# A change to a kernel

A Trainium2 kernel in raw Bass. Each change is traced through the code before it is run; then its result is given, and at the end why.

## The inputs

From the reference program:

~~~python
D_MODEL = 2048
BATCH = 1
SEQ = 512
DEPTH = 1
CTX_LEN = 256
GRID_W = 64
W_CONV = 1024
CONV_K = 3
SSM_H = 16
SSM_P = 64
W_SSM = 1024
SSM_G = W_SSM // SSM_H
W_FFT = 1024
FFT_GROUPS = 4
FFT_GW = W_FFT // FFT_GROUPS
N_BRANCH = 3
RMS_EPS = 1e-6
U_OFF = 4 * W_CONV
IN_WIDTH = 4 * W_CONV + 2 * W_SSM + 2 * W_FFT + N_BRANCH * D_MODEL
kernel_name = "hybrid_conv_s5_fnet_parallel_dit_block"
_drawn_inputs = setup_inputs
def setup_inputs(seed: int = 0) -> dict:
    key = jax.random.key(seed)
    ks = jax.random.split(key, 26)
    f32 = jnp.float32
    nrm = lambda k, shape, std: jax.random.normal(k, shape, f32) * std
    inp = {}
    inp['x'] = nrm(ks[0], (BATCH, SEQ, D_MODEL), 1.0)
    inp['c'] = nrm(ks[1], (BATCH, D_MODEL), 1.0)
    inp['ctx'] = nrm(ks[2], (BATCH, CTX_LEN, D_MODEL), 1.0)
    inp['c_ctx'] = nrm(ks[3], (D_MODEL,), 1.0)
    inp['w_ada'] = nrm(ks[4], (DEPTH, D_MODEL, 3 * D_MODEL), 0.5 * D_MODEL ** -0.5)
    inp['b_ada'] = nrm(ks[5], (DEPTH, 3 * D_MODEL), 0.01)
    inp['g_pre'] = 1.0 + nrm(ks[6], (DEPTH, D_MODEL), 0.02)
    inp['g_post'] = 1.0 + nrm(ks[7], (DEPTH, D_MODEL), 0.02)
    inp['w_in'] = nrm(ks[8], (DEPTH, D_MODEL, IN_WIDTH), D_MODEL ** -0.5)
    inp['conv_w'] = nrm(ks[9], (DEPTH, CONV_K, W_CONV), CONV_K ** -0.5)
    inp['ssm_lam_re'] = -0.5 + nrm(ks[10], (DEPTH, 2, SSM_G, SSM_P), 0.01)
    inp['ssm_lam_im'] = (math.pi * jnp.arange(SSM_P, dtype=f32)
                         + nrm(ks[11], (DEPTH, 2, SSM_G, SSM_P), 0.01))
    inp['ssm_log_dt'] = jax.random.uniform(ks[12], (DEPTH, 2, SSM_G), f32,
                                           minval=math.log(1e-3), maxval=math.log(1e-1))
    inp['ssm_b_re'] = nrm(ks[13], (DEPTH, 2, SSM_G, SSM_P, SSM_H), (2 * SSM_H) ** -0.5)
    inp['ssm_b_im'] = nrm(ks[14], (DEPTH, 2, SSM_G, SSM_P, SSM_H), (2 * SSM_H) ** -0.5)
    inp['ssm_c_re'] = nrm(ks[15], (DEPTH, 2, SSM_G, SSM_H, SSM_P), SSM_P ** -0.5)
    inp['ssm_c_im'] = nrm(ks[16], (DEPTH, 2, SSM_G, SSM_H, SSM_P), SSM_P ** -0.5)
    inp['ssm_d'] = nrm(ks[17], (DEPTH, W_SSM), 1.0)
    inp['glu_wa'] = nrm(ks[18], (DEPTH, W_SSM, W_SSM), W_SSM ** -0.5)
    inp['glu_wb'] = nrm(ks[19], (DEPTH, W_SSM, W_SSM), W_SSM ** -0.5)
    inp['fourier_w'] = nrm(ks[20], (DEPTH, W_FFT, W_FFT), W_FFT ** -0.5)
    inp['proj_a'] = nrm(ks[21], (DEPTH, W_CONV, D_MODEL), W_CONV ** -0.5)
    inp['proj_b'] = nrm(ks[22], (DEPTH, W_SSM, D_MODEL), W_SSM ** -0.5)
    inp['proj_c'] = nrm(ks[23], (DEPTH, W_FFT, D_MODEL), W_FFT ** -0.5)
    inp['w_out'] = nrm(ks[24], (DEPTH, D_MODEL, D_MODEL), D_MODEL ** -0.5)
    return inp
def setup_inputs(seed=0):
    import zlib
    import numpy as np
    out = dict(_drawn_inputs(seed))
    spreads = {}
    factors = {'ctx': 64.0,
     'c_ctx': 64.0,
     'b_ada': 4.727,
     'g_pre': 5.057,
     'g_post': 67.201,
     'ssm_lam_re': 64.0,
     'ssm_lam_im': 37.824,
     'ssm_log_dt': 44.936,
     'ssm_b_re': 55.168,
     'ssm_b_im': 54.864,
     'ssm_c_re': 54.632,
     'ssm_c_im': 52.896,
     'ssm_d': 4.103,
     'glu_wa': 3.598,
     'glu_wb': 5.848,
     'proj_b': 3.57,
     'fourier_w': 2.997,
     'proj_c': 2.998}
    for name, (base, spread) in spreads.items():
        noise = np.random.default_rng([zlib.crc32(name.encode()), seed]).standard_normal(out[name].shape)
        drawn = base * np.exp(spread * noise) if base else spread * noise
        out[name] = __import__('jax').numpy.asarray(drawn.astype(out[name].dtype))
    for name, factor in factors.items():
        out[name] = (out[name] * factor).astype(out[name].dtype)
    return out
~~~

## The kernel

This version passes the check below. Parts that the changes do not touch are left out, as marked.

~~~python
import math
import numpy as np
import concourse.bass as bass
from concourse import mybir
F32 = mybir.dt.float32
F32R = mybir.dt.float32r
I32 = mybir.dt.int32
ALU = mybir.AluOpType
ACT = mybir.ActivationFunctionType
D = 2048
T = 512
TC = 256
GRID = 64
W = 1024
H, P, G = 16, 64, 64
# ... lines 16 to 19 left out
L = 8
NC, NX = TC // L, T // L
NQ = NC + NX
TU = TC + T
GB = 128 // H
NB = G // GB
PB = GB // 2
COL = dict(xa=0, ba=W, ca=2 * W, za=3 * W, u=4 * W, zb=5 * W, f=6 * W, zc=7 * W, gl=8 * W)
NSLOT = 4
TAB = 2 * (L + 1) * 2 * GB + 2 * 2 * GB * H
GC = 256
UNIT = 8
V_BADA, V_GPRE, V_CONV, V_C, V_CC, V_END = 0, 32, 48, 72, 88, 104
class Count:
    def __init__(self, eng, sem):
        self.eng, self.sem, self.n, self.added = eng, sem, 0, 0
    def add(self, ins):
        ins.then_inc(self.sem, 1)
# ... lines 38 to 40 left out
    def wait(self, n=None):
        self.eng.wait_ge(self.sem, self.n if n is None else n)
# ... lines 43 to 59 stand in the diff
            b_re, b_im, c_re, c_im, ssm_d, glu_wa, glu_wb, fourier_w, proj_a, proj_b, proj_c, w_out,
            dft_w, dft_t, out):
# ... lines 62 to 66 left out
    def at(name, shape, off, dt=F32):
        n = int(np.prod(shape[1:])) * 4
        assert off + n <= top, (name, off, n, top)
        return nc.alloc_sbuf_tensor_at(name, shape, dt, offset=off)
# ... lines 71 to 73 left out
        def __call__(self, name, shape, dt=F32):
# ... lines 75 to 79 left out
    ident = keep("ident", [128, 128])
# ... lines 81 to 85 left out
    dtab = keep("dtab", [128, G])
    wslot_at = keep.p
    wslot = keep("wslot", [128, NSLOT, UNIT * 128])
    hx_at = keep.p
    wlo = at("wlo", [128, NSLOT, UNIT * 128], wslot_at, F32R)
# ... lines 91 to 93 left out
    whi = keep("whi", [128, 2, UNIT * 128], F32R)
# ... lines 95 to 99 left out
    PWr = r("PWr", [128, 7, 64])
    PWi = r("PWi", [128, 7, 64])
    R8 = r("R8", [128, 64])
    tab_at = r.p
    tab = r("tab", [128, TAB])
# ... lines 105 to 111 stand in the diff
    Cp = r("Cp", [128, 2, GB, (L + 1) * H])
    VT = r("VT", [128, 2, GB, 128])
    Z = at("Z", [128, 2, 2, PB, NQ], r.p - 2 * GB * 128 * 4)
    M = r("M", [128, GB, 128])
    Tl = r("Tl", [16, GB, 15 * H])
    U = r("U", [128, GB, NQ])
    S = r("S", [128, 2, 2, PB, NQ])
    PH = r("PH", [128, 2, 2, PB, NQ])
# ... lines 120 to 130 stand in the diff
    hcl_at = r.p
    hcl = r("hcl", [128, KD, TC], F32R)
# ... lines 133 to 194 left out
    y_dram = nc.dram_tensor("y_dram", (128, NB * T), F32, kind="Internal").ap()
    ss = nc.alloc_psum_tensor("ss", [128, 4, 512], F32)
    ac = nc.alloc_psum_tensor("ac", [128, 4, 512], F32)
    sem = nc.alloc_semaphore
    ada_in, u_out, gw_in = ([sem(f"{name}{i}") for i in range(n)]
                            for name, n in (("ada_in", 4), ("u_out", 2), ("gw_in", 4)))
    w_in_s = [sem(f"w_in{i}") for i in range(NSLOT)]
    ac_free = [sem(f"ac_free{i}") for i in range(4)]
    dve_s, act_s, pool_s = (sem(name) for name in ("dve_steps", "act_steps", "pool_steps"))
    vec_in, x_in, ssm_in, b_in, ada_used, w_used, id_done, vec_ps, vec_cp = map(
        sem, "vec_in x_in ssm_in b_in ada_used w_used id_done vec_ps vec_cp".split())
    sg_done, cs_done, row_cp, col_ps, col_cp, zn_done, p0_ps, p0_cp, brw_done = map(
        sem, "sg_done cs_done row_cp col_ps col_cp zn_done p0_ps p0_cp brw_done".split())
    pw_tab, bb_done, var_done, rt_done, rs_done, y_done, h_ps, h_done, ac_done = map(
# ... lines 209 to 218 stand in the diff
        sem, "ml_done o_free gate_used gate_out a_done m_done ge_in ge_th gl_sig".split())
    gl_done, pw_done, p_cp, p_ps, dft_in, zc_sig, gb_ps, gg_done, gp_in = map(
        sem, "gl_done pw_done p_cp p_ps dft_in zc_sig gb_ps gg_done gp_in".split())
    sq_done, o_done, xr_in, out_s, gpr_ps = map(
        sem, "sq_done o_done xr_in out_s gpr_ps".split())
# ... lines 224 to 235 left out
    U0, A0 = [0], [0]
# ... lines 237 to 244 left out
    def unit(k, i, j):
        per = len(stream[k][1](0)) if k < 8 else 8
        return i * per + (U0[k] + j), (U0[k] + j) % NSLOT, \
            i * (per * 16 // NSLOT) + ((U0[k] + j) // NSLOT + 1) * 16
# ... lines 249 to 251 left out
    def _(sp):
        for rr, src in ((V_BADA, b_ada[0:1, 0:2 * D]), (V_GPRE, g_pre[0:1, :]), (V_CONV, conv_w),
                        (V_C, c[0:1, :]), (V_CC, c_ctx.rearrange("(a n) -> a n", a=1))):
# ... lines 255 to 267 left out
        for i, src in enumerate((lam_re, lam_im)):
            sp.dma_start(lam[:, i, :], src[0].rearrange("d g p -> (d g) p")).then_inc(ssm_in, 16)
# ... lines 270 to 278 left out
        for n in range(4, 32):
            ada_unit(n)
            if n in EXTRAS:
                dst, src, done = others.pop(0)
                sp.dma_start(dst, src).then_inc(done, 16)
        assert not others
        def gate_loads(br, i, j):
            if j == 0 and (br or not isinstance(i, int)):
                col = i * GC + (br * 4 - 1) * GC
                if not isinstance(col, int):
                    sp.compute_val(col * 4)
                sp.wait_ge(gate_used, i * KD + br * 4 * KD)
                sp.dma_start(gate_dram[:, bass.ds(i * GC + (br * 4 - 1) * GC, GC)], gacc[:, :]).then_inc(gate_out, 16)
# ... lines 292 to 299 stand in the diff
                    sp.compute_val((i * GC + (2 * D + br * 4 * GC)) * 4)
                if br or not isinstance(i, int) or r > 3:
# ... lines 302 to 305 left out
        def u_store(i, j):
            if not isinstance(i, int):
                sp.compute_val((i * 2 + j) * (TU * 4))
            sp.wait_ge(ac_free[2 * j], i + 1)
            sp.dma_start(u_dram[:, bass.ds((i * 2 + j) * TU, TU)], uS[:, j, :]).then_inc(u_out[j], 16)
# ... lines 311 to 334 stand in the diff
        for src in (Ar[:, :, :], Ai[:, :, :]):
            for e in range(L + 1):
                sp.dma_start(tab_dram.rearrange("p (b n) -> p b n", n=TAB)[:, :, at_:at_ + 16],
                             src[:, e, :].rearrange("p (b n) -> p b n", n=16)).then_inc(tab_out, 16)
                at_ += 16
        for src in (B1, C1):
            sp.dma_start(tab_dram.rearrange("p (b n) -> p b n", n=TAB)[:, :, at_:at_ + 256],
                         src[:, :, :].rearrange("p (b c) h -> p b (c h)", c=16)).then_inc(tab_out, 16)
            at_ += 256
# ... lines 344 to 351 stand in the diff
                    cc = (ii * m + jj) * 128 + col
                    if not isinstance(cc, int):
                        sp.compute_val(cc * 4)
                    if not isinstance(u, int) or u >= NSLOT:
                        sp.wait_ge(w_used, u - (NSLOT - 1))
                    cc = (ii * m + jj) * 128 + col
                    sp.dma_start(wslot[:, s, :].rearrange("p (k c) -> p k c", k=UNIT),
                                 mat[row:row + 1024, bass.ds(cc, 128)]
                                 .rearrange("(k p) c -> p k c", p=128)).then_inc(w_in_s[s], 16)
                    if k == 0 and j % 2 and not (isinstance(i, int) and i == 0):
                        u_store(i - 1, j // 2)
                    if k == 1 and j == 1 and isinstance(i, int) and i == 0:
                        u_store(KW // 2 - 1, 0)
                        u_store(KW // 2 - 1, 1)
                        sp.wait_ge(tab_out, 16 * TAB_STORES)
                        for q in range(2):
                            sp.wait_ge(u_out[q], 8 * NB)
                        sp.wait_ge(w_used, U0[1])
                        tab_load(0)
# ... lines 371 to 383 stand in the diff
                sp.dma_start(fw_dram[r0 + 129:r0 + FGW, :].rearrange("r (a c) -> a r c", a=2),
                             fourier_w[r0 + 129:r0 + FGW, :].rearrange("r (a c) -> a r c", a=2)[:, ::-1, :])\
                    .then_inc(fw_out, 16)
            if k == 5:
                sp.wait_ge(fw_out, 32 * FG)
                sp.wait_ge(w_used, U0[5])
                sp.dma_start(dftw[:, :, :], dft_w.rearrange("(k p) c -> p k c", p=128)).then_inc(dft_in, 16)
                sp.dma_start(dftt[:, :, :, :], dft_t.rearrange("a (k p) c -> p a k c", p=128)).then_inc(dft_in, 16)
        for cb in range(4):
            for j in range(8):
                u = U0[-1] + cb * 8 + j
                sp.wait_ge(w_used, u - (NSLOT - 1))
# ... lines 396 to 398 left out
                if cb == 0 and j == 3:
                    sp.wait_ge(w_used, U0[-1])
# ... lines 401 to 413 left out
    def _(pool):
        st = Count(pool, pool_s)
# ... lines 416 to 424 left out
        def lo(k, i, j):
            u, s, _ = unit(k, i, j)
# ... lines 427 to 467 stand in the diff
        pe.wait_ge(id_done, 1)
        pe.wait_ge(vec_in, 96)
        tr(ss[:, 0, 0:V_END], vrow[:, :], ident[0:V_END, 0:V_END])
        tr(ss[:, 1, 0:G], drow[:, :, :].rearrange("n l h -> n (l h)"), ident[0:G, 0:G]).then_inc(vec_ps, 1)
# ... lines 472 to 512 left out
        for k in range(KD):
# ... lines 514 to 518 left out
            for t in range(CT):
                last = tr(ss[:, b + 1, t * 128:(t + 1) * 128], cn[:, t, k * 128:(k + 1) * 128], ident[:, :])
            last.then_inc(h_ps, 1)
# ... lines 522 to 528 stand in the diff
                pe.wait_ge(ac_free[bank], i * (ACCS[k] // 4) + ((A0[k] + a) // 4 + mix))
            for v in range(nu):
                u, s, arrived = unit(k, i, j + v)
                h = (U0[k] + j + v) % 2
                pe.wait_ge(w_hi, u + 1)
                for q in range(UNIT):
                    w = whi[:, h, q * 128:(q + 1) * 128]
                    xh, xl = rhs(v * UNIT + q)
                    mm(ac[:, bank, :], w, xh, start=(v == 0 and q == 0), stop=False)
                    mm(ac[:, bank, :], w, xl, start=False, stop=False)
                pe.wait_ge(w_lo, u + 1)
                for q in range(UNIT):
# ... lines 541 to 546 stand in the diff
                    n = i * 4 + a
                    if a >= 4 or not isinstance(n, int) or n >= 4:
                        pe.wait_ge(ac_free[a], i)
                for v in range(2):
                    u, s, _ = unit(0, i, 2 * j + v)
                    pe.wait_ge(w_hi, u + 1)
                    for q in range(UNIT):
                        n = v * UNIT + q
                        if isinstance(i, int) and i == 0 and j == 0:
                            pe.wait_ge(h_done, n + 1)
                            pe.wait_ge(hc_done, n + 1)
# ... lines 558 to 563 left out
                    pe.wait_ge(w_lo, u + 1)
                    for q in range(UNIT):
                        n = v * UNIT + q
                        w = wlo[:, s, q * 128:(q + 1) * 128]
                        f = dict(start=False, stop=(n == KD - 1))
                        mm(ac[:, 2 * j, :], w, hxh[:, n, :], **f)
# ... lines 570 to 581 stand in the diff
            product(1, b, 2, 2, 1, xs_of)
            pe.wait_ge(u_in, b * (16 * L) + 16 * L)
            for d in range(2):
                pe.wait_ge(vt_cp, 2 * b + 1 + d)
                for g in range(GB):
                    last = mm(ss[:, 2 * d + g // 4, (g % 4) * NQ:(g % 4 + 1) * NQ], VT[:, d, g, :], U[:, g, :],
                              start=True, stop=True)
                last.then_inc(s_ps, 1)
# ... lines 590 to 600 stand in the diff
            pe.wait_ge(t_add, b + 1)
# ... lines 602 to 613 stand in the diff
                    product(k, i, 3 * j, 2, 2 * j, xs_of)
                    if j == 0:
                        pe.wait_ge(*ready)
                    product(k, i, 3 * j + 2, 1, 2 * j + 1, ba_of)
# ... lines 618 to 668 left out
        for cb in range(4):
# ... lines 670 to 672 left out
            for j in range(8):
                u, s, _ = unit(8, cb, j)
# ... lines 675 to 705 left out
    def _(act):
        st = Count(act, act_s)
        a = nc.scalar.activation
        cp = lambda o, i, scale=1.0: nc.scalar.activation(o, i, ACT.Copy, scale=scale)
# ... lines 710 to 725 left out
        for h in range(H):
            for ri in range(2):
                pr = slice(64 * ri, 64 * ri + 64)
# ... lines 729 to 742 left out
        def hi(k, i, j):
            u, s, arrived = unit(k, i, j)
            if k or j > 1 or not isinstance(i, int) or i:
                act.wait_ge(w_used, u - 1)
            act.wait_ge(w_in_s[s], arrived)
            cp(whi[:, (U0[k] + j) % 2, :], wslot[:, s, :]).then_inc(w_hi, 1)
        for k in range(KD):
            act.wait_ge(ht_done, k + 1)
            cp(hxh[:, k, :], htmp[:, k % 3, 0:T])
            cp(hch[:, k, :], htmp[:, k % 3, T:TU]).then_inc(hh_done, 1)
# ... lines 753 to 755 left out
        def u_turn(i):
            for j in range(2):
                hi(0, i, 2 * j + 2)
                hi(0, i, 2 * j + 3)
                act.wait_ge(w_used, i * 4 + (2 * j + 2))
# ... lines 761 to 763 left out
                o = uS[:, j, :].rearrange("p (l c) -> p l c", c=NQ)
                cp(o[:, :, 0:NC], places(ac[:, 2 * j + 1, 0:TC])).then_inc(ac_free[2 * j + 1], 1)
# ... lines 766 to 783 stand in the diff
            if not first:
                act.wait_ge(x_done, b)
# ... lines 786 to 789 left out
                last.then_inc(vt_cp, 1)
            hi(1, b, 4)
# ... lines 792 to 808 stand in the diff
            act.wait_ge(k_ps, b + 1)
# ... lines 810 to 817 stand in the diff
            act.wait_ge(t_add, b + 1)
            if not first:
                act.wait_ge(y_ps, b)
# ... lines 821 to 833 stand in the diff
            if n >= 4:
                act.wait_ge(hl_done, n - 3)
            cp(hit[:, n % 4, :], Abr[:, sl(n, T)]).then_inc(hit_done, 1)
        act.wait_ge(hl_done, KW)
        def merge(k):
            def body(i):
                for j in range(4):
                    hi(k, i, 3 * j + 2)
                    hi(k, i, 3 * j + 3)
                    act.wait_ge(w_used, i * 12 + (U0[k] + 3 * j + 2))
                    if j:
                        freed(act, k, i, 2 * j - 1)
                    elif not isinstance(i, int) or i:
                        freed(act, k, i - 1, 7)
                    a(gsig[:, :], ac[:, (2 * j) % 4, :], ACT.Sigmoid).then_inc(ac_free[(2 * j) % 4], 1)
                    hi(k, i, 3 * j + 4)
                    if k == 2 and j % 2:
                        act.wait_ge(ge_in, i * 2 + (j + 1) // 2)
                        a(gtm1[:, :], gtm1[:, :], ACT.Tanh, scale=math.sqrt(2.0 / math.pi)).then_inc(ge_th, 1)
# ... lines 853 to 927 left out
    def _(dve):
        st = Count(dve, dve_s)
        v = nc.vector
        tt, ts_, stt, cpy = v.tensor_tensor, v.tensor_scalar, v.scalar_tensor_tensor, v.tensor_copy
        link = st.link
# ... lines 933 to 1007 left out
        for _ in range(3):
# ... lines 1009 to 1022 left out
        for n, dst in ((4, PWr[:, 0, :]), (5, PWi[:, 0, :]), (6, R8[:, :])):
            for s in range(2):
                pr = slice(64 * s, 64 * s + 64)
# ... lines 1026 to 1031 left out
        for n0, m in ((1, 1), (2, 2), (4, 4)):
# ... lines 1033 to 1035 left out
            ta = tq[:, 0:8 * m, :].rearrange("p (m a) h -> p m (a h)", m=m)
            tb = tq[:, 32:32 + 8 * m, :].rearrange("p (m a) h -> p m (a h)", m=m)
# ... lines 1038 to 1043 left out
        for n in range(6):
            re, im = PWr[:, n, :], PWi[:, n, :]
# ... lines 1046 to 1077 left out
        def context_lo(k):
            dve.wait_ge(hh_done, k + 1)
            tt(hcl[:, k, :], htmp[:, k % 3, T:TU], hch[:, k, :].bitcast(F32), ALU.subtract).then_inc(hc_done, 1)
        for k in range(KD):
# ... lines 1082 to 1084 left out
            if k >= 3:
                dve.wait_ge(h_done, k - 2)
                dve.wait_ge(hc_done, k - 2)
# ... lines 1088 to 1093 left out
        def powers(dst, A, e0, n, rev, b, d, T1, T2, tmp):
            shape = [128, GB, n, H]
# ... lines 1096 to 1099 left out
            if rev:
                o, tmp = o[:, :, ::-1, :], tmp[:, :, ::-1, :]
# ... lines 1102 to 1152 stand in the diff
            tt(zi, pr, si, ALU.mult)
            tt(t1[:, 0:n], pi, si, ALU.mult)
# ... lines 1155 to 1160 stand in the diff
                        q = Z[:, ri, d, l, :]
                        rr = R8[:, bass.ds(b * 8 + d * 4 + l, 1)]
# ... lines 1163 to 1173 stand in the diff
                tt(oa3, P_(0), S_(ri), ALU.mult)
                last = tt(ob3, P_(1), S_(1 - ri), ALU.mult)
            link(last)
            for ri in range(2):
                op = ALU.subtract if ri == 0 else ALU.add
                for s in range(2):
                    for d in range(2):
                        oa, ob = (t1[64 * s:64 * s + 64, (2 * ri + k) * 512 + d * 256:(2 * ri + k) * 512 + d * 256 + 256]
                                  .rearrange("p (l c) -> p l c", l=PB) for k in range(2))
# ... lines 1183 to 1193 stand in the diff
            tt(sg[:, :], sg[:, :], ac[:, 3, :], ALU.mult).then_inc(ac_free[3], 1)
# ... lines 1195 to 1227 stand in the diff
            if r == 0:
                if br or not isinstance(i, int):
# ... lines 1230 to 1235 left out
        def split(hi, lo, src=gt[:, :]):
            link(cpy(hi, src))
            return tt(lo, src, hi.bitcast(F32), ALU.subtract)
        by_place = lambda q: q.rearrange("p (c l) -> p l c", l=L)
        def gelu_in(b):
            dve.wait_ge(y_in, 16)
# ... lines 1242 to 1253 left out
        def merge(k, br):
            def body(i):
                for j in range(4):
                    o = mT[:, bass.ds(i * (4 * T) + j * T, T)]
                    lo(k, i, 3 * j + 2)
                    if br < 2:
                        for r in (0, 1):
                            gate_tile(br, i, 4 * j + r)
                    lo(k, i, 3 * j + 3)
                    if br < 2:
                        for r in (2, 3):
                            gate_tile(br, i, 4 * j + r)
                    freed(dve, k, i, 2 * j)
                    dve.wait_ge(w_used, i * 12 + (U0[k] + 3 * j + 3))
                    free = ac_free[(2 * j + 1) % 4]
                    if br and (j or not isinstance(i, int) or i):
                        dve.wait_ge(m_done, i * 4 + (16 * (br - 1) + j))
                    tt(o if br == 0 else gtm2[:, :], ac[:, (2 * j + 1) % 4, :], gsig[:, :], ALU.mult)\
                        .then_inc(free, 1)
                    lo(k, i, 3 * j + 4)
                    if br == 0 and j % 2:
                        gelu_in(i * 2 + j // 2)
                        gelu_out(i * 2 + j // 2)
                    if br:
                        freed(dve, k, i, 2 * j + 1)
                        tt(o if br == 1 else gt[:, :], o, gtm2[:, :], ALU.add).then_inc(m_done, 1)
                    if br == 2:
                        dve.wait_ge(m_done, i * 4 + (16 + j + 1))
                        n = bass.ds(i * 4 + j, 1)
# ... lines 1283 to 1289 stand in the diff
        def glu_turn(i):
            for j in range(4):
# ... lines 1292 to 1298 left out
                dve.wait_ge(w_used, i * 16 + (U0[3] + 4 * j + 4))
# ... lines 1300 to 1361 left out
        for cb in range(4):
            for j in range(2 if cb else 9, 10 if cb < 3 else 8):
                lo(8, cb, j)
            for t in range(TT):
                dve.wait_ge(sq_done, 4 * cb + t + 1)
                w = slice(cb * 512, cb * 512 + 512)
                tt(Og[:, t, w], (ac, ss)[cb % 2][:, t, :], GG[:, w], ALU.mult).then_inc(o_free, 1)
# ... lines 1369 to 1375 left out
        for t in range(TT):
            for h in range(2):
                o = Og[:, t, h * D // 2:(h + 1) * D // 2]
                stt(o, o, small[:, 52 + t:53 + t], xr[:, t, h * D // 2:(h + 1) * D // 2], ALU.mult, ALU.add)\
# ... lines 1380 to 1386 stand in the diff
         'fourier_w', 'proj_a', 'proj_b', 'proj_c', 'w_out']
def fourier_tables():
# ... lines 1389 to 1405 left out
        args.append(nc.dram_tensor(name, a.shape, mybir.dt.from_np(a.dtype), kind="ExternalInput").ap())
# ... lines 1407 to 1410 left out
~~~

## The check

Each version is built for the chip and then run in the instruction-level simulator with its race detector on. The run must end, and the outputs must be finite and agree with the reference within bounds. A version can fail by a data race, a semaphore race, a deadlock, NaN or inf, wrong values, a read of memory that it has not written, or a refusal by the build. The simulator fills memory that was never written with NaN and refuses most reads of bytes that still belong to an earlier tile.

## Change 1, to the kernel above

~~~diff
--- before.py
+++ after.py
@@ -43,17 +43,19 @@
     def link(self, ins):
         self.add(ins)
         self.wait()
-def repeat(eng, n, body, counts=(), peel=0):
+def repeat(eng, n, body, counts=(), peel=0, tail=0):
     starts = [c.n for c, _ in counts]
     for i in range(peel):
         body(i)
-    if peel < n:
-        with eng.Fori(peel, n) as i:
+    if peel < n - tail:
+        with eng.Fori(peel, n - tail) as i:
             for (c, per), s in zip(counts, starts):
                 c.n = i * per + s
             body(i)
     for (c, per), s in zip(counts, starts):
-        c.n = s + n * per
+        c.n = s + (n - tail) * per
+    for i in range(n - tail, n):
+        body(i)
 def sl(i, size):
     return bass.ds(i * size, size)
 def program(nc, x, c, ctx, c_ctx, w_ada, b_ada, g_pre, g_post, w_in, conv_w, lam_re, lam_im, log_dt,
@@ -105,7 +107,6 @@
     tAr, tAi = (tab[:, n * (L + 1) * 16:(n + 1) * (L + 1) * 16].rearrange("p (e c) -> p e c", c=16) for n in range(2))
     tB1, tC1 = (tab[:, 2 * (L + 1) * 16 + n * 256:2 * (L + 1) * 16 + (n + 1) * 256]
                 .rearrange("p (c h) -> p c h", h=H) for n in range(2))
-    ys = r("ys", [128, GB, NX])
     block_at = r.p
     V = r("V", [128, 2, GB, L * H])
     t1 = r("t1", [128, GB * (L + 1) * H * 2])
@@ -120,11 +121,15 @@
     X = r("X", [128, 2, PB, 2, NX])
     B2 = r("B2", [128, 2, GB, H])
     C2 = r("C2", [128, 2, GB, H])
-    gph = r("gph", [128, 2, 8, 32])
+    yo = r("yo", [128, T])
     xas = r("xas", [128, T])
     cv = r("cv", [128, T])
     cy = r("cy", [128, T])
     sg = r("sg", [128, T])
+    yt = r("yt", [NX, GB * 128])
+    Elo = r("Elo", [128, 2, 64, 16])
+    Ehi = r("Ehi", [128, 2, 64, NQ // 16])
+    dd = r("dd", [H, GB, H])
     hch = at("hch", [128, KD, TC], abr_at, F32R)
     htmp = at("htmp", [128, 3, TU], tab_at)
     r = Region(tab_at + 3 * TU * 4)
@@ -209,10 +214,10 @@
         sem, "pw_tab bb_done var_done rt_done rs_done y_done h_ps h_done ac_done".split())
     v_done, vt_ps, vt_cp, s_ps, s_cp, k_ps, t_cp, t_add, cp_done = map(
         sem, "v_done vt_ps vt_cp s_ps s_cp k_ps t_cp t_add cp_done".split())
-    m_in, x_done, y_ps, y_pre, ph_done, sig_done, bc2, fw_out, hc_done = map(
-        sem, "m_in x_done y_ps y_pre ph_done sig_done bc2 fw_out hc_done".split())
-    zeroed, y128_ps, mix_done, tab_out, tab_in, u_in, us_done, y_out, y_in = map(
-        sem, "zeroed y128_ps mix_done tab_out tab_in u_in us_done y_out y_in".split())
+    m_in, x_done, y_ps, sig_done, bc2, fw_out, hc_done = map(
+        sem, "m_in x_done y_ps sig_done bc2 fw_out hc_done".split())
+    zeroed, y128_ps, mix_done, tab_out, tab_in, u_in, yt_cp, yb_ps, yb_cp, y_out, y_in = map(
+        sem, "zeroed y128_ps mix_done tab_out tab_in u_in yt_cp yb_ps yb_cp y_out y_in".split())
     ht_done, hh_done, w_hi, w_lo, hit_done, hl_done, hs_done, b2_done, ba_done = map(
         sem, "ht_done hh_done w_hi w_lo hit_done hl_done hs_done b2_done ba_done".split())
     ml_done, o_free, gate_used, gate_out, a_done, m_done, ge_in, ge_th, gl_sig = map(
@@ -292,8 +297,7 @@
             if j == 0 and br == 0 and isinstance(i, int):
                 sp.wait_ge(a_done, NB)
                 y_store(NB - 1)
-                sp.wait_ge(y_out, 16 * L * NB)
-                sp.wait_ge(y_ps, NB)
+                sp.wait_ge(y_out, 16 * NB)
                 sp.dma_start(yin[:, :], y_dram[:, :]).then_inc(y_in, 16)
             for r in range(4 * j, 4 * j + 4):
                 if not isinstance(i, int):
@@ -311,24 +315,23 @@
         def tab_load(b):
             if not isinstance(b, int):
                 sp.compute_val(b * (TAB * 4))
+            if not isinstance(b, int) or b:
                 sp.wait_ge(cp_done, b)
             sp.dma_start(tab[:, :], tab_dram[:, bass.ds(b * TAB, TAB)]).then_inc(tab_in, 16)
         def u_load(b):
             for l in range(L):
                 if not isinstance(b, int):
                     sp.compute_val((b * TU + l * NQ) * 4)
+                if not isinstance(b, int) or b:
                     sp.wait_ge(y_ps, b)
-                    sp.wait_ge(us_done, b)
                 sp.dma_start(U[H * l:H * l + H, :, :],
                              u_dram.rearrange("(g h) n -> h g n", h=H)[:, :, bass.ds(b * TU + l * NQ, NQ)])\
                     .then_inc(u_in, 16)
         def y_store(b):
-            for l in range(L):
-                if not isinstance(b, int):
-                    sp.compute_val((b * T + l * NX) * 4)
-                sp.wait_ge(y_pre, b + 1)
-                sp.dma_start(y_dram.rearrange("(g h) n -> h g n", h=H)[:, :, bass.ds(b * T + l * NX, NX)],
-                             ys[H * l:H * l + H, :, :]).then_inc(y_out, 16)
+            if not isinstance(b, int):
+                sp.compute_val(b * (T * 4))
+            sp.wait_ge(yb_cp, b + 1)
+            sp.dma_start(y_dram[:, bass.ds(b * T, T)], yo[:, :]).then_inc(y_out, 16)
         sp.wait_ge(bb_done, 1)
         sp.wait_ge(p0_cp, 3)
         at_ = 0
@@ -344,8 +347,6 @@
         for k, (turns, units) in enumerate(stream):
             per = len(units(0))
             def body(i):
-                if k == 1 and not (isinstance(i, int) and i == 0):
-                    tab_load(i)
                 for j, (mat, row, col, (ii, m, jj)) in enumerate(units(i)):
                     u = i * per + (U0[k] + j)
                     s = (U0[k] + j) % NSLOT
@@ -371,13 +372,16 @@
                         u_load(0)
                     if k == 1 and j == 3 and not (isinstance(i, int) and i == 0):
                         u_load(i)
+                    if k == 1 and j == 4 and not (isinstance(i, int) and i == 0):
                         y_store(i - 1)
+                    if k == 1 and j == 5 and not (isinstance(i, int) and i == NB - 1):
+                        tab_load(i + 1)
                     if k == 5 and j == 2 and isinstance(i, int):
                         sp.wait_ge(gate_used, D // GC * KD)
                         sp.dma_start(gate_dram[:, D - GC:D], gacc[:, :]).then_inc(gate_out, 16)
                     if k in (2, 4) and j % 3 == 2:
                         gate_loads(k // 2 - 1, i, j // 3)
-            repeat(sp, turns, body, peel=(1 if k < 3 or k == 5 else 0))
+            repeat(sp, turns, body, peel=(1 if k < 3 or k == 5 else 0), tail=(1 if k == 1 else 0))
             if k in (1, 2, 3, 4):
                 r0 = (k - 1) * FGW
                 sp.dma_start(fw_dram[r0:r0 + 129, :], fourier_w[r0:r0 + 129, :]).then_inc(fw_out, 16)
@@ -427,41 +431,11 @@
             pool.wait_ge(w_hi, u + 1)
             g.tensor_tensor(wlo[:, s, :], wslot[:, s, :], whi[:, (U0[k] + j) % 2, :].bitcast(F32), ALU.subtract)\
                 .then_inc(w_lo, 1)
-        def conv_turn(b):
-            if not (isinstance(b, int) and b == 0):
-                pool.wait_ge(x_done, b)
-            re, im = (PH[:, ri].rearrange("p d l q -> p (d l) q") for ri in range(2))
-            n, lev = 1, 0
-            while n < NQ:
-                m = min(n, NQ - n)
-                pr, pi = (w[:, lev, sl(b, 8)].unsqueeze(2).to_broadcast([128, 8, m]) for w in (PWr, PWi))
-                g.tensor_tensor(re[:, :, n:n + m], re[:, :, 0:m], pr, ALU.mult)
-                g.tensor_tensor(im[:, :, n:n + m], re[:, :, 0:m], pi, ALU.mult)
-                ta = gph[:, 0, :, 0:m]
-                tb = gph[:, 1, :, 0:m]
-                g.tensor_tensor(ta, im[:, :, 0:m], pi, ALU.mult)
-                st.link(g.tensor_tensor(tb, im[:, :, 0:m], pr, ALU.mult))
-                g.tensor_tensor(re[:, :, n:n + m], re[:, :, n:n + m], ta, ALU.subtract)
-                last = g.tensor_tensor(im[:, :, n:n + m], im[:, :, n:n + m], tb, ALU.add)
-                n, lev = n + m, lev + 1
-                if n < NQ:
-                    st.link(last)
-                if lev == 5:
-                    lo(1, b, 2)
-                if lev == 6:
-                    lo(1, b, 3)
-            last.then_inc(ph_done, 1)
-            for j in range(4, 10):
-                lo(1, b, j)
         for j in range(2):
             lo(0, 0, j)
         for i in range(KW // 2):
             for j in range(2, 6):
                 lo(0, i, j)
-        pool.wait_ge(w_used, U0[1])
-        g.memset(PH[:, 0, :, :, 0:1].rearrange("p d l q -> p (d l) q"), 1.0)
-        st.link(g.memset(PH[:, 1, :, :, 0:1].rearrange("p d l q -> p (d l) q"), 0.0))
-        repeat(pool, NB, conv_turn, [(st, 13)], peel=1)
     @blk.tensor
     def _(pe):
         mm, tr = nc.tensor.matmul, nc.tensor.transpose
@@ -522,7 +496,7 @@
         xs_of = lambda q: (hxh[:, q, :], hxl[:, q, :])
         ba_of = lambda q: (bah[:, q, :], bal[:, q, :])
         b2_of = lambda q: (b2nd[:, q, 0, :], b2nd[:, q, 1, :])
-        def product(k, i, j, nu, a, rhs):
+        def product(k, i, j, nu, a, rhs, mid=None):
             bank = a % 4
             mix = MIX if k >= 6 and bank < 2 else 0
             if A0[k] + a >= 4 or not isinstance(i, int) or i:
@@ -541,6 +515,8 @@
                     last = mm(ac[:, bank, :], wlo[:, s, q * 128:(q + 1) * 128], rhs(v * UNIT + q)[0],
                               start=False, stop=(v == nu - 1 and q == UNIT - 1))
                 last.then_inc(w_used, 1)
+                if mid is not None and v == 0:
+                    mid()
         def u_turn(i):
             for j in range(2):
                 for a in (2 * j, 2 * j + 1):
@@ -570,12 +546,20 @@
                         last = mm(ac[:, 2 * j + 1, 0:TC], w, hch[:, n, :], **f)
                     last.then_inc(w_used, 1)
         repeat(pe, KW // 2, u_turn, peel=1)
+        def y_back(b):
+            pe.wait_ge(yt_cp, 1)
+            pe.wait_ge(yt_cp, b)
+            for l in range(L):
+                last = tr(ss[:, 3, l * NX:(l + 1) * NX],
+                          yt[:, l * 128:(l + 1) * 128], ident[0:NX, 0:NX])
+            last.then_inc(yb_ps, 1)
         def conv_turn(b):
-            product(1, b, 0, 2, 0, xs_of)
+            first = isinstance(b, int) and b == 0
+            product(1, b, 0, 2, 0, xs_of, mid=None if first else (lambda: y_back(b)))
             pe.wait_ge(v_done, b + 1)
-            if not (isinstance(b, int) and b == 0):
-                pe.wait_ge(y_pre, b)
             for d in range(2):
+                if d and not first:
+                    pe.wait_ge(yb_cp, b)
                 for g in range(GB):
                     last = tr(ss[:, 2 * d + g // 4, (g % 4) * 128:(g % 4 + 1) * 128], V[:, d, g, :], ident[:, :])
                 last.then_inc(vt_ps, 1)
@@ -590,11 +574,12 @@
             product(1, b, 4, 2, 2, xs_of)
             pe.wait_ge(s_cp, 2 * b + 2)
             pe.wait_ge(cp_done, b + 1)
-            for d in range(2):
-                for g in range(GB):
+            for n in range(4):
+                for dq in range(4):
+                    d, g = dq // 2, 4 * (dq % 2) + n
                     at0 = (L - 1) * H if d == 0 else 0
                     cp0 = 0 if d == 0 else H
-                    last = mm(ss[0:H, 2 * d + g // 4, (g % 4) * 128:(g % 4 + 1) * 128],
+                    last = mm(ss[32 * dq:32 * dq + H, 0, n * 128:(n + 1) * 128],
                               V[:, d, g, at0:at0 + H], Cp[:, d, g, cp0:cp0 + L * H], start=True, stop=True)
             last.then_inc(k_ps, 1)
             product(1, b, 6, 2, 3, xs_of)
@@ -602,12 +587,13 @@
             pe.wait_ge(x_done, b + 1)
             pe.wait_ge(m_in, b * 128 + 128)
             for g in range(GB):
-                o = ss[:, 0, g * NX:(g + 1) * NX]
-                mm(o, M[:, g, :], U[:, g, NC:NQ], start=True, stop=False)
-                mm(o, Cp[:, 0, g, H:(L + 1) * H], X[:, 0, g // 2, g % 2, :], start=False, stop=False)
-                last = mm(o, Cp[:, 1, g, 0:L * H], X[:, 1, g // 2, g % 2, :], start=False, stop=True)
+                o = ss[0:NX, g // 4, (g % 4) * 128:(g % 4 + 1) * 128]
+                mm(o, U[:, g, NC:NQ], M[:, g, :], start=True, stop=False)
+                mm(o, X[:, 0, g // 2, g % 2, :], Cp[:, 0, g, H:(L + 1) * H], start=False, stop=False)
+                last = mm(o, X[:, 1, g // 2, g % 2, :], Cp[:, 1, g, 0:L * H], start=False, stop=True)
             last.then_inc(y_ps, 1)
         repeat(pe, NB, conv_turn, peel=1)
+        y_back(NB)
         def merge(k, ready):
             def body(i):
                 for j in range(4):
@@ -766,18 +752,32 @@
                 act.wait_ge(ac_free[2 * j + 1], i + 1)
                 cp(o[:, :, NC:NQ], places(ac[:, 2 * j, :])).then_inc(ac_free[2 * j], 1)
         repeat(act, KW // 2, u_turn, peel=1)
-        def conv_turn(b):
-            first = isinstance(b, int) and b == 0
-            if not first:
+        def turned_tables(b):
+            act.wait_ge(tab_in, b * 16 + 16)
+            if not (isinstance(b, int) and b == 0):
                 act.wait_ge(v_done, b)
                 act.wait_ge(cp_done, b)
-            act.wait_ge(tab_in, b * 16 + 16)
             for T2, T1, sign in ((B2, tB1, -1.0), (C2, tC1, 1.0)):
                 s1, s2 = T1[64:128], T1[0:64]
                 cp(T2[0:64].rearrange("p d g h -> p (d g) h"), s1, sign)
                 last = cp(T2[64:128].rearrange("p d g h -> p (d g) h"), s2, 1.0 if sign < 0 else -1.0)
             last.then_inc(bc2, 1)
+        def y_cols(b):
+            act.wait_ge(y_ps, b)
+            cp(yt[:, :].rearrange("c (l g h) -> c g l h", g=GB, l=L),
+               ss[0:NX, 0:2, :].rearrange("c q (g l h) -> c (q g) l h", l=L, h=H)).then_inc(yt_cp, 1)
+        def y_rows(b):
+            act.wait_ge(yb_ps, b)
+            if not (isinstance(b, int) and b == 1):
+                act.wait_ge(y_out, b * 16 - 16)
+            cp(yo[:, :], ss[:, 3, :]).then_inc(yb_cp, 1)
+        def conv_turn(b):
+            first = isinstance(b, int) and b == 0
+            if not first:
+                y_cols(b)
             hi(1, b, 2)
+            if not first:
+                y_rows(b)
             hi(1, b, 3)
             act.wait_ge(w_used, b * 8 + (U0[1] + 2))
             cp(xas[:, :], ac[:, 0, :]).then_inc(ac_free[0], 1)
@@ -792,17 +792,16 @@
             hi(1, b, 5)
             for d in range(2):
                 act.wait_ge(s_ps, 2 * b + (d + 1))
-                for q in range(2):
-                    for ri in range(2):
-                        for s in range(2):
-                            src = ss[64 * ri:64 * ri + 64, 2 * d + q, 0:4 * NQ].rearrange(
-                                "p (l s c) -> p l s c", l=2, s=2)[:, :, s, :]
-                            dst = S[64 * s:64 * s + 64, ri, d, 2 * q:2 * q + 2, :]
-                            if d == 0:
-                                last = cp(dst, src)
-                            else:
-                                cp(dst[:, :, 0:NC], src[:, :, NC - 1::-1])
-                                last = cp(dst[:, :, NC:NQ], src[:, :, NQ - 1:NC - 1:-1])
+                for ri in range(2):
+                    for s in range(2):
+                        src = ss[64 * ri:64 * ri + 64, 2 * d:2 * d + 2, 0:4 * NQ].rearrange(
+                            "p q (l s c) -> p q l s c", l=2, s=2)[:, :, :, s, :]
+                        dst = S[64 * s:64 * s + 64, ri, d, :, :].rearrange("p (q l) c -> p q l c", q=2)
+                        if d == 0:
+                            last = cp(dst, src)
+                        else:
+                            cp(dst[:, :, :, 0:NC], src[:, :, :, NC - 1::-1])
+                            last = cp(dst[:, :, :, NC:NQ], src[:, :, :, NQ - 1:NC - 1:-1])
                 last.then_inc(s_cp, 1)
             hi(1, b, 6)
             hi(1, b, 7)
@@ -810,8 +809,8 @@
             if not first:
                 act.wait_ge(m_in, b * 128)
             for q in range(2):
-                back = ss[0:H, 2 + q, :].rearrange("p (g c) -> p g c", g=4)
-                forth = ss[0:H, q, :].rearrange("p (g c) -> p g c", g=4)
+                back = ss[64 + 32 * q:64 + 32 * q + H, 0, :].rearrange("p (g c) -> p g c", g=4)
+                forth = ss[32 * q:32 * q + H, 0, :].rearrange("p (g c) -> p g c", g=4)
                 cp(Tl[:, 4 * q:4 * q + 4, 0:128], back)
                 last = cp(Tl[:, 4 * q:4 * q + 4, 128:240], forth[:, :, H:128])
             last.then_inc(t_cp, 1)
@@ -821,13 +820,18 @@
             for j in range(L):
                 act.dma_start(M[H * j:H * j + H, :, :], Tl[:, :, (L - 1 - j) * H:(L - 1 - j) * H + 128])\
                    .then_inc(m_in, 16)
+            if not (isinstance(b, int) and b == NB - 1):
+                turned_tables(b + 1)
             hi(1, b, 8)
             hi(1, b, 9)
             act.wait_ge(w_used, b * 8 + (U0[1] + 8))
             if not first:
                 act.wait_ge(a_done, b)
             a(sg[:, :], ac[:, 3, :], ACT.Sigmoid).then_inc(sig_done, 1)
-        repeat(act, NB, conv_turn, peel=1)
+        turned_tables(0)
+        repeat(act, NB, conv_turn, peel=1, tail=1)
+        y_cols(NB)
+        y_rows(NB)
         act.wait_ge(cp_done, NB)
         act.wait_ge(a_done, NB)
         for n in range(KW):
@@ -1102,51 +1106,91 @@
             w1, w2 = (q.unsqueeze(2).to_broadcast(shape) for q in (T1, T2))
             tt(o, br, w1, ALU.mult)
             return tt(tmp, bi, w2, ALU.mult), o
-        def conv_turn(b):
-            dyn = not isinstance(b, int)
+        def lo(k, i, j):
+            u, s, _ = unit(k, i, j)
+            dve.wait_ge(w_hi, u + 1)
+            tt(wlo[:, s, :], wslot[:, s, :], whi[:, (U0[k] + j) % 2, :].bitcast(F32), ALU.subtract)\
+                .then_inc(w_lo, 1)
+        def unit_phases():
+            tmp = S[:, :, :, :, :].rearrange("p a d l c -> p (a d l c)")
+            for E, lev0, count in ((Elo, 0, 16), (Ehi, 4, NQ // 16)):
+                v.memset(E[:, 0, :, 0:1].rearrange("p m c -> p (m c)"), 1.0)
+                link(v.memset(E[:, 1, :, 0:1].rearrange("p m c -> p (m c)"), 0.0))
+                n, lev = 1, lev0
+                while n < count:
+                    m = min(n, count - n)
+                    pr, pi = (w[:, lev, :].unsqueeze(2).to_broadcast([128, 64, m]) for w in (PWr, PWi))
+                    er, ei_ = E[:, 0, :, 0:m], E[:, 1, :, 0:m]
+                    ta, tb = (tmp[:, q * 512:q * 512 + 64 * m].rearrange("p (a m) -> p a m", m=m) for q in range(2))
+                    tt(E[:, 0, :, n:n + m], er, pr, ALU.mult)
+                    tt(E[:, 1, :, n:n + m], er, pi, ALU.mult)
+                    tt(ta, ei_, pi, ALU.mult)
+                    link(tt(tb, ei_, pr, ALU.mult))
+                    tt(E[:, 0, :, n:n + m], E[:, 0, :, n:n + m], ta, ALU.subtract)
+                    link(tt(E[:, 1, :, n:n + m], E[:, 1, :, n:n + m], tb, ALU.add))
+                    n, lev = n + m, lev + 1
+        def phases(b):
+            shape = [128, 8, NQ // 16, 16]
+            hr, hi_ = (Ehi[:, ri, sl(b, 8), :].unsqueeze(3).to_broadcast(shape) for ri in range(2))
+            lr, li = (Elo[:, ri, sl(b, 8), :].unsqueeze(2).to_broadcast(shape) for ri in range(2))
+            by = lambda q: q.rearrange("p (m h l) -> p m h l", m=8, l=16)
+            pr, pi = (PH[:, ri].rearrange("p d l c -> p (d l c)") for ri in range(2))
+            ta, tb = t1[:, 0:8 * NQ], t1[:, 8 * NQ:16 * NQ]
+            tt(by(pr), hr, lr, ALU.mult)
+            tt(by(pi), hr, li, ALU.mult)
+            tt(by(ta), hi_, li, ALU.mult)
+            link(tt(by(tb), hi_, lr, ALU.mult))
+            tt(pr, pr, ta, ALU.subtract)
+            link(tt(pi, pi, tb, ALU.add))
+        def state_mults(b):
             dve.wait_ge(bc2, b + 1)
-            if dyn or b:
+            if not (isinstance(b, int) and b == 0):
                 dve.wait_ge(k_ps, b)
-                dve.wait_ge(y_ps, b)
             for d in range(2):
                 tmp = t1[:, d * 1152:d * 1152 + 1024].rearrange("p (g m h) -> p g m h", g=GB, m=L)
                 last, o = powers(V[:, d], (tAr, tAi), 0, L, d == 0, b, d, tB1[:, d * 8:d * 8 + 8, :],
                                  B2[:, d], tmp)
             link(last)
+        def state_adds():
             for d in range(2):
                 tmp = t1[:, d * 1152:d * 1152 + 1024]
                 o = V[:, d].rearrange("p g m -> p (g m)")
                 last = tt(o, o, tmp, ALU.add)
             last.then_inc(v_done, 1)
+        def conv_turn(b):
+            dyn = not isinstance(b, int)
+            f = lambda q: q.rearrange("p d l c -> p (d l c)")
             dve.wait_ge(v_done, b + 1)
+            if dyn or b:
+                dve.wait_ge(y_ps, b)
             for d in range(2):
                 tmp = t1[:, d * 1152:d * 1152 + 1152].rearrange("p (g m h) -> p g m h", g=GB, m=L + 1)
                 last, o = powers(Cp[:, d], (tAr, tAi), 0, L + 1, d == 1, b, d,
                                  tC1[:, d * 8:d * 8 + 8, :], C2[:, d], tmp)
             link(last)
+            lo(1, b, 2)
             for d in range(2):
                 o = Cp[:, d].rearrange("p g m -> p (g m)")
                 last = tt(o, o, t1[:, d * 1152:(d + 1) * 1152], ALU.add)
             last.then_inc(cp_done, 1)
+            lo(1, b, 3)
             dve.wait_ge(cp_done, b + 1)
+            phases(b)
+            tt(dd[:, :, :], ident[0:H, 0:H].unsqueeze(1).to_broadcast([H, GB, H]),
+               dtab[0:H, sl(b, GB)].unsqueeze(2).to_broadcast([H, GB, H]), ALU.mult)
+            lo(1, b, 4)
             dve.wait_ge(w_used, b * 8 + (U0[1] + 4))
             freed(dve, 1, b, 0)
             tt(cv[:, :], ac[:, 1, :], xas[:, :], ALU.mult).then_inc(ac_free[1], 1)
             freed(dve, 1, b, 1)
-            dve.wait_ge(u_in, b * (16 * L) + 16 * L)
-            if dyn or b:
-                dve.wait_ge(y_out, b * (16 * L))
-            tt(ys[:, :, :], U[:, :, NC:NQ], dtab[:, sl(b, GB)].unsqueeze(2).to_broadcast([128, GB, NX]), ALU.mult)\
-                .then_inc(us_done, 1)
             cw = lambda k: vcv[:, bass.ds(b * 3 + k, 1)]
             rows_of = lambda q: q[:, :].rearrange("p (r c) -> p r c", c=GRID)
             link(ts_(cy[:, :], cv[:, :], cw(1), None, ALU.mult))
             y3, c3 = rows_of(cy), rows_of(cv)
             link(stt(y3[:, :, 1:], c3[:, :, :GRID - 1], cw(0), y3[:, :, 1:], ALU.mult, ALU.add))
             link(stt(y3[:, :, :GRID - 1], c3[:, :, 1:], cw(2), y3[:, :, :GRID - 1], ALU.mult, ALU.add))
+            lo(1, b, 5)
             dve.wait_ge(s_cp, 2 * b + 2)
-            dve.wait_ge(ph_done, b + 1)
-            f = lambda q: q.rearrange("p d l c -> p (d l c)")
             sr, si, pr, pi, zr, zi = (f(q[:, ri]) for q in (S, PH, Z) for ri in range(2))
             n = 2 * PB * NQ
             tt(zr, pr, sr, ALU.mult)
@@ -1155,6 +1199,7 @@
             link(tt(t1[:, n:2 * n], pi, sr, ALU.mult))
             tt(zr, zr, t1[:, 0:n], ALU.add)
             link(tt(zi, zi, t1[:, n:2 * n], ALU.subtract))
+            lo(1, b, 6)
             for ri in range(2):
                 for d in range(2):
                     for l in range(PB):
@@ -1163,11 +1208,17 @@
                         last = v.tensor_tensor_scan(S[:, ri, d, l, :], rr.to_broadcast([128, NQ]), q, 0.0,
                                                     ALU.mult, ALU.add)
             link(last)
+            lo(1, b, 7)
+            dve.wait_ge(t_cp, b + 1)
+            for q in range(2):
+                o = dd[:, 4 * q:4 * q + 4, :]
+                last = tt(o, o, ss[32 * q:32 * q + H, 0, :].rearrange("p (g c) -> p g c", g=4)[:, :, 0:H], ALU.add)
+            link(last)
+            o = Tl[:, :, 112:128]
+            tt(o, o, dd[:, :, :], ALU.add).then_inc(t_add, 1)
             w = slice(NC - 1, NQ - 1)
-            ta, tb = (t1[:, n * i:n * i + 512].rearrange("p (d l c) -> p d l c", d=2, l=PB) for i in range(2))
             g3 = lambda q: q.rearrange("p d l c -> p (d l) c")
             P_, S_ = (lambda ri: g3(PH[:, ri])[:, :, w]), (lambda ri: g3(S[:, ri])[:, :, w])
-            xs = []
             for ri in range(2):
                 oa, ob = (t1[:, (2 * ri + k) * 512:(2 * ri + k + 1) * 512] for k in range(2))
                 oa3, ob3 = (q.rearrange("p (m c) -> p m c", c=NX) for q in (oa, ob))
@@ -1183,11 +1234,14 @@
                         dst = X[64 * ri:64 * ri + 64, d, :, s, :]
                         last = tt(dst if d == 0 else dst[:, :, ::-1], oa, ob, op)
             last.then_inc(x_done, 1)
-            dve.wait_ge(t_cp, b + 1)
-            for q in range(2):
-                o = Tl[:, 4 * q:4 * q + 4, 112:128]
-                last = tt(o, o, ss[0:H, q, :].rearrange("p (g c) -> p g c", g=4)[:, :, 0:H], ALU.add)
-            last.then_inc(t_add, 1)
+            dve.wait_ge(x_done, b + 1)
+            more = dyn or b < NB - 1
+            if more:
+                state_mults(b + 1)
+            lo(1, b, 8)
+            if more:
+                state_adds()
+            lo(1, b, 9)
             dve.wait_ge(w_used, b * 8 + (U0[1] + 8))
             dve.wait_ge(sig_done, b + 1)
             tt(cy[:, :], cy[:, :], ac[:, 2, :], ALU.mult).then_inc(ac_free[2], 1)
@@ -1195,33 +1249,27 @@
             freed(dve, 1, b, 2)
             freed(dve, 1, b, 3)
             tt(Abr[:, sl(b, T)], cy[:, :], sg[:, :], ALU.mult).then_inc(a_done, 1)
-            dve.wait_ge(y_ps, b + 1)
-            dve.wait_ge(us_done, b + 1)
-            yo = ys[:, :, :].rearrange("p g c -> p (g c)")
-            tt(yo, yo, ss[:, 0, :], ALU.add).then_inc(y_pre, 1)
         st.add(cpy(vcv[:, :].rearrange("p (b k) -> p k b", k=3),
                    vecs[:, V_CONV:V_CONV + 24].rearrange("p (k b) -> p k b", k=3)))
         st.wait()
+        dve.wait_ge(tab_out, 16 * TAB_STORES)
+        unit_phases()
         dve.wait_ge(w_used, U0[1])
-        dve.wait_ge(tab_out, 16 * TAB_STORES)
         for j in range(2):
             dve.wait_ge(u_out[j], 8 * NB)
-        repeat(dve, NB, conv_turn, [(st, CONV_STEPS)], peel=1)
+        state_mults(0)
+        state_adds()
+        dve.wait_ge(w_lo, U0[1] + 2)
+        repeat(dve, NB, conv_turn, [(st, CONV_STEPS)], peel=1, tail=1)
         dve.wait_ge(a_done, NB)
-        dve.wait_ge(y_pre, NB)
+        dve.wait_ge(yb_cp, NB)
         dve.wait_ge(y_ps, NB)
         dve.wait_ge(m_in, 128 * NB)
-        dve.wait_ge(y_out, 16 * L * NB)
         for n in range(KW):
             src = Abr[:, sl(n, T)]
             dve.wait_ge(hit_done, n + 1)
             tt(bal[:, n, :], src, hit[:, n % 4, :].bitcast(F32), ALU.subtract).then_inc(hl_done, 1)
             cpy(bah[:, n, :], src).then_inc(hs_done, 1)
-        def lo(k, i, j):
-            u, s, _ = unit(k, i, j)
-            dve.wait_ge(w_hi, u + 1)
-            tt(wlo[:, s, :], wslot[:, s, :], whi[:, (U0[k] + j) % 2, :].bitcast(F32), ALU.subtract)\
-                .then_inc(w_lo, 1)
         def gate_tile(br, i, r):
             n = i * KD + (br * 4 * KD + r)
             dve.wait_ge(gw_in[r % 4], i * 64 + (br * 256 + r // 4 * 16 + 16))
@@ -1283,7 +1331,6 @@
                         split(mhi[:, n, :].rearrange("p a t -> p (a t)"),
                               mlo[:, n, :].rearrange("p a t -> p (a t)")).then_inc(ml_done, 1)
             repeat(dve, KD // 4, body, [(st, (10, 0, 4)[br])], peel=(1 if br < 2 else 0))
-        dve.wait_ge(w_lo, U0[2] + 2)
         merge(2, 0)
         freed(dve, 2, 3, 5)
         freed(dve, 2, 3, 7)
@@ -1380,7 +1427,7 @@
                     .then_inc(o_done, 1)
     block.__exit__(None, None, None)
 EXTRAS = (5, 6, 8, 9, 11, 13, 15, 17, 19, 21)
-CONV_STEPS = 9
+CONV_STEPS = 12
 TAB_STORES = 2 * (L + 1) + 2
 NAMES = ['x', 'c', 'ctx', 'c_ctx', 'w_ada', 'b_ada', 'g_pre', 'g_post', 'w_in', 'conv_w', 'ssm_lam_re',
          'ssm_lam_im', 'ssm_log_dt', 'ssm_b_re', 'ssm_b_im', 'ssm_c_re', 'ssm_c_im', 'ssm_d', 'glu_wa', 'glu_wb',
~~~

### Trace

1. The hunks, in the diff's order.
 - `repeat` gains `tail`.
 - `ys` and `gph` go. `yo`, `yt`, `Elo`, `Ehi` and `dd` come.
 - Semaphores `y_pre`, `ph_done` and `us_done` go. `yt_cp`, `yb_ps` and `yb_cp` come.
 - SP: one `y_store` DMA per turn, and `tab_load(i + 1)` at `j == 5`.
 - Pool: its conv turn is removed.
 - PE: a `mid` hook and `y_back`. The K matmuls go to ss bank 0 at partitions 0/32/64/96. y is computed transposed into banks 0 and 1.
 - ACT: `turned_tables`, `y_cols` and `y_rows`; merged S copies; new `back`/`forth` partitions.
 - DVE: `lo`, `unit_phases`, `phases`, split state steps, and D folded into Tl through `dd`.
 - `CONV_STEPS` goes from 9 to 12.

2. Step counter: does 12 match? The links in a middle turn are Cp 1, phases 2, the three `cy` links, Z products and Z sums 2, scans 1, `dd` 1, rotation 1, and `state_mults` 1, which is 12. The last turn skips `state_mults` (11), but it is static under `tail=1`. `c.n = s + (n - tail) * per` is set before it runs, so its 11 links count from the true value.

3. y layout. `yt` column l*128+g*16+h is filled from `ss[0:NX, 0:2, :]`, whose columns are g*128+l*16+h. The copy has three free dims on each side. `y_back` transposes [64,128] slices to ss[:,3,l*64:(l+1)*64], so the partition is g*16+h and the column is l*NX+c. The old store put the same channel and column in `y_dram`. Swapping operands turns M^T U into U^T M: contraction 128 and output 64x128. Each group opens with `start=True` and finishes before the next group in its bank, so clearing the bank's bits loses no open sum.

4. The D term. M row block j, column block l reads Tl at (7-j+l)*16, so l=j gives 112:128. `dd[h',g,h] = ident*dtab[h',g]`, plus the forth part `[:, :, 0:H]`, is added there. That is exactly D on the diagonal. The old `ys` term is covered.

5. K placement. dq 0,1 (d=0, g 0-3 and 4-7) sit at partitions 0 and 32; dq 2,3 (d=1) sit at 64 and 96. `forth` reads 32q and `back` reads 64+32q. All starts are quadrant starts. Could DVE and ACT collide in bank 0? DVE waits `t_cp, b + 1`, ACT's last read there. PE waits `t_add, b + 1` before the y matmuls. The DVE add has one PSUM input and one SBUF input, which is legal.

6. Banks across turns. y(b-1) lies in banks 0,1; ACT reads it after `y_ps, b`. PE overwrites them with V transposes only after `y_back(b)` waited `yt_cp, b`. Bank 3: the S data there was copied before `s_cp, 2 * b + 2`. y_back writes it, ACT reads it, and PE waits `yb_cp, b` before d=1. For b=1, 2 and the final `y_back(NB)` the values 1, 2 and 8 fit.

7. Buffers yt and yo. `y_cols(b)` rewrites yt after `y_ps` b, which PE posts after `y_back(b-1)`. `y_rows(b)` waits y_out 16b-16, meaning stores 0..b-2 have landed, and the next store is issued only after `yb_cp` b. For b=2 this is 16. Full multiples of 16 are the values the Trainium skill's DMA page requires for landed data.

8. Is there a cycle between the mid hook and ACT? Unit 0 of the turn has hi and lo from the previous turn's j=8. PE posts `w_used`, then waits yt_cp. ACT's `y_cols(b)` needs only y_ps. Its `hi(1,b,2)` needs w_used for unit 0, already posted. `y_rows` needs yb_ps, which follows. SP at j=4 waits `yb_cp` after units 2 and 3 were loaded. No circle.

9. DVE now blocks on `lo`. lo 2 and 3 precede PE's units 2,3. lo 4 needs hi 4, behind both vt copies, and PE's transposes need only v_done and yb_cp. lo 5 precedes the `s_cp` wait. lo 6 and 7 need hi 6,7, behind w_used of units 4 and 5, whose lo is done. Then comes t_cp: K needs cp_done and s_cp, both earlier. lo 8 follows `bc2, b+2`. ACT's `turned_tables(b+1)` needs SP's table load, issued at j=5 once cp_done b+1 is up, plus v_done b+1. All come earlier.

10. Two engines increment w_lo. Pool ends at U0[1]+2, and DVE waits `w_lo, U0[1] + 2` before its first. The turn ends with units up to U0[2]+1, after which merge continues on DVE, so the removed wait is same-engine order.

11. Reuse. V is rewritten after `k_ps, b+1`; Cp and X after `y_ps, b`; t1 after `x_done, b + 1`; B2 and C2 after v_done and cp_done; tab after cp_done. U has only PE readers left, so `y_ps` suffices for `u_load`. PH is written after the prior turn's x_done.

12. Phases. Elo doubles through levels 0-3 to 16 entries. Ehi uses levels 4, 5, 6 for 1, 2, then 2 of 4, giving 6 = 96/16. The largest temporary is 64*8=512 floats, at 0 and 512 of S's 1536. PH column 16h+l is Ehi[h]*Elo[l]. The products use three free dims, and t1 halves of 768 fit 2304.

13. Is `unit_phases` before `w_used, U0[1]` safe? S starts at tab+13216 floats (800+2048+2304+2304+2048+1024+1920+768). hcl occupies tab+2304 to tab+6400 floats. Elo starts at tab+21408. Sources of the table stores are drained by `tab_out`. The remaining overlays (uS among them) are in left-out lines; a 1536-float uS near hcl's end would stay clear.

14. Dropped end waits. DVE no longer waits y_out before bah and bal, and SP dropped y_ps before yin. yin follows y_out, hence yb_cp, yt_cp and y_ps. ACT's first `gsig` write follows hi(2,0,3), whose load SP issues after that y_out wait; DVE's mT write follows gw_in, likewise. Only hit, bah and bal could meet yo, about 68,000 bytes past block_at; together they take 40,960. Their address is left out.

15. Space: growth is 1024+2048+768+128-512 = 3456 floats, 13,824 B. The visible large buffers come near 209 KB of about 213 KB, but several sizes and `top` are left out, so the total cannot be formed.

16. Weighing: no printed line yields a fault. The riskiest new access is `unit_phases` writing S and Elo early, closed by `dve.wait_ge(tab_out, ...)` and the offsets of step 13. The remaining doubt is the hidden layout and space. The forecast is that the version passes.

Verdict before the run: it passes the check (chance of passing: 77 in 100).

### Result

The version passed the check. It also gave the right result on a Trainium2 chip.

## Why change 1 passed

A near version failed with a data race:

~~~text
RaceCondition: Single-core race (core 0)
READ(U_73) without proper synchronization with prior op WRITE(U_73) that updates u_in to 912, but this READ only waited on u_in >= 896. The prior op is SDMA packets on HWDGE queue of SP (qSPDynamicHW) engines 0,1,2,3,4,5,6,7,8,9,10,11,12,13,14,15 (#225 on engine 0).
Prior Instruction I-509 :  SP DMACopy out=[dt.float32@U_73_set:[[768, 16], [96, 8], [1, 96]]] in=[dt.float32@u_dram_set+5376:[[6144, 16], [98304, 8], [1, 96]]] queue=qSPDynamicHW mode=Copy oob_is_err=True cce_op=AluOpType.bypass single_packet=False ant_dge_precooked=True  update:S[u_in]+=16
[cut]
~~~

From that version to this one:

~~~diff
--- before.py
+++ after.py
@@ -323,4 +323,5 @@
                 if not isinstance(b, int):
                     sp.compute_val((b * TU + l * NQ) * 4)
+                if not isinstance(b, int) or b:
                     sp.wait_ge(y_ps, b)
                 sp.dma_start(U[H * l:H * l + H, :, :],
@@ -547,4 +548,5 @@
         repeat(pe, KW // 2, u_turn, peel=1)
         def y_back(b):
+            pe.wait_ge(yt_cp, 1)
             pe.wait_ge(yt_cp, b)
             for l in range(L):
~~~

The weak place is the last turn. `repeat(sp, ..., tail=(1 if k == 1 else 0))` makes turn NB - 1 = 7 static, so its `u_load(7)` gets a plain int. In the near version the `y_ps` wait stood only under `if not isinstance(b, int):`, so that turn skipped it.

The message fits. Source offset 5376 = 7·768 with l = 0 is the first load of turn 7, taking `u_in` to 7·128 + 16 = 912. The read had waited only for 6·128 + 128 = 896, turn 6's count.

The slot wait before that load, `w_used` ≥ 75 - 3 = 72, is met once turn 6's last product ends. PE issues turn 6's y matmuls, which read `U[:, g, NC:NQ]`, only after that. They are the likely reader, since the message does not name it.

The passing version adds `if not isinstance(b, int) or b:` above `sp.wait_ge(y_ps, b)`. Turn 7 therefore waits for `y_ps` 7, posted by turn 6's last y matmul. The other added line, `pe.wait_ge(yt_cp, 1)`, does not touch `U`, and `y_back` is only called with b of at least 1, so the wait for b already implies it. Before change 1 only turn 0 was static, and it needs no such wait. The rule comes from code and message: a buffer that another engine reads may be reloaded only after a wait or barrier that covers its last reader.

The trace in hindsight. The forecast was right. The step nearest the risk is 11: "U has only PE readers left, so `y_ps` suffices for `u_load`". That is true, but it does not show that the wait is emitted in static turn 7. Step 2 noticed that the last turn is static and used this only for link counts; step 1 leaves the new guards out.

Recounted and correct are the 12 links, S at 13216 floats, Elo at 21408 and growth of 3456 floats.

Steps 13, 14 and 15 rested on left-out layout lines, 13 partly on a guessed place for uS and 15 on a rough total. The pass settles the space, and for this simulated run the overlays.

To carry over. When a change peels a loop's last turn into static code, check every wait guarded by `isinstance(b, int)`: a bare `if not isinstance(b, int):` written to skip turn 0 also drops the wait in the new static last turn.
